# A change to a kernel

A Trainium2 kernel in raw Bass. Each change is traced through the code before it is run; then its result is given, and at the end why.

## The inputs

From the reference program:

~~~python
D_MODEL = 1024
BATCH = 1
SEQ = 1024
DEPTH = 1
GRID_W = 64
N_MEM = 256
HEAD_DIM = 64
NA_HEADS = 8
NA_WIDTH = NA_HEADS * HEAD_DIM
NA_KH = 8
NA_KW = 16
RW_HEADS = 4
RW_WIDTH = RW_HEADS * HEAD_DIM
RW_LORA_W = 64
RW_LORA_A = 64
RW_LORA_G = 128
RW_PROJ = 3 * RW_WIDTH + 2 * RW_LORA_W + 2 * RW_LORA_A + RW_LORA_G
MEM_HEADS = 4
MEM_WIDTH = MEM_HEADS * HEAD_DIM
D_MIX = NA_WIDTH + RW_WIDTH + MEM_WIDTH
P_IN = 3 * NA_WIDTH + RW_PROJ + MEM_WIDTH
MOE_GROUPS = 4
MOE_EXPERTS_PER_GROUP = 4
MOE_EXPERTS = MOE_GROUPS * MOE_EXPERTS_PER_GROUP
MOE_TOP_K = 2
MOE_D_FF = 512
MOE_BLOCK = 128
RMS_EPS = 1e-6
RW_GN_EPS = 64e-5
kernel_name = 'hybrid_natten_rwkv7_hmoe_encoder'
~~~

The reference program's inputs, by name, type and shape:

~~~text
x: float32 [1, 1024, 1024]
mem: float32 [1, 256, 1024]
attn_norm_w: float32 [1, 1024]
w_in: float32 [1, 1024, 2944]
na_q_norm_w: float32 [1, 64]
na_k_norm_w: float32 [1, 64]
na_rpb: float32 [1, 8, 15, 31]
rw_mu_prev: float32 [1, 1152]
rw_mu_next: float32 [1, 1152]
rw_w0: float32 [1, 2, 256]
rw_w2: float32 [1, 2, 64, 256]
rw_a0: float32 [1, 2, 256]
rw_a2: float32 [1, 2, 64, 256]
rw_g2: float32 [1, 128, 256]
rw_k_k: float32 [1, 256]
rw_k_a: float32 [1, 256]
rw_r_k: float32 [1, 4, 64]
rw_ln_w: float32 [1, 256]
rw_ln_b: float32 [1, 256]
mem_norm_w: float32 [1, 1024]
w_mem_kv: float32 [1, 1024, 512]
mem_q_norm_w: float32 [1, 64]
mem_k_norm_w: float32 [1, 64]
w_out: float32 [1, 1024, 1024]
ffn_norm_w: float32 [1, 1024]
moe_w_group: float32 [1, 1024, 4]
moe_b_group: float32 [1, 4]
moe_w_expert: float32 [1, 1024, 16]
moe_b_expert: float32 [1, 16]
moe_w_gate: float32 [1, 16, 1024, 512]
moe_w_up: float32 [1, 16, 1024, 512]
moe_w_down: float32 [1, 16, 512, 1024]
~~~

## The kernel

This version passes the check below. Parts that the changes do not touch are left out, as marked.

~~~python
from contextlib import ExitStack
import math
import concourse.bass as bass
from concourse import mybir
F32 = mybir.dt.float32
I32 = mybir.dt.int32
ALU = mybir.AluOpType
ACT = mybir.ActivationFunctionType
AX = mybir.AxisListType
ds = bass.ds
P = 128
D = 1024
KD = D // P
SEQ = 1024
TT = SEQ // P
NMEM = 256
HD = 64
# ... lines 18 to 21 left out
RW_PAIRS = 2
# ... lines 23 to 25 left out
CHUNK = 64
NCH = SEQ // CHUNK
# ... lines 28 to 66 left out
CCOLS = dict(ident=128, pair_ones=128, ones=128, before=128, fold=64, eps=1, gn_eps=1,
# ... lines 68 to 98 left out
S_R, S_K, S_V, S_LW, S_LA, S_LG = (C_RW + n for n in (0, 2, 4, 6, 7, 8))
S_BONUS = (S_R, S_R + 1)
UNITS = [(d, p) for d in range(2) for p in range(RW_PAIRS)]
HALVES = [(h, half) for h in range(2) for half in range(2)]
SIDE = 32
def step_chunk(i, d):
    return i if d == 0 else NCH - 1 - i
# ... lines 106 to 121 left out
    width, at, skip, run = (KEY_WIDTH[v], 0, KW // 2 - 1, KW) if v == MID else (PITCH, 1, SIDE_Q if v == LEFT else 0, KW + SIDE_Q - 1)
# ... lines 123 to 148 left out
def projection(nc, s):
    with ExitStack() as c:
        def sb(name, shape):
            return c.enter_context(nc.sbuf_tensor("pj_" + name, shape, F32))
        def sem(name):
            return c.enter_context(nc.semaphore("pj_" + name))
        F_B, F_A, F_R, F_K = range(4)
        w = sb("w", [P, 2, KD, P])
        unit = [sb(f"unit{d}", [P, NCH, 4, CHUNK]) for d in range(2)]
        qw = sb("qw", [P, 2])
        spare = sb("spare", [P, 1])
        one = sb("one", [P, 1])
        one_in = sem("one_in")
        keep = sb("keep", [P, RWC])
        ps = c.enter_context(nc.psum_tensor("pj_ps", [P, 2, 2, 512], F32))
# ... lines 164 to 192 left out
        vt = s.proj[:, S_K:S_K + 2, :].rearrange("p n (c v) -> p n c v", v=HD)
# ... lines 194 to 215 left out
        def chunks(ap):
            return ap.rearrange("p (c t) -> p c t", t=CHUNK)
# ... lines 218 to 253 left out
        def _(sp):
# ... lines 255 to 261 left out
            def store_inverses(p):
                sp.wait_ge(finished, p + 1)
                for d, src in enumerate((ti[p], am[p])):
# ... lines 265 to 276 left out
            for t, col in enumerate(ORDER[:PLAIN_TILES]):
# ... lines 278 to 314 left out
        def _(pe):
# ... lines 316 to 328 left out
            def lora_pair(w, rhs, p):
# ... lines 330 to 332 left out
                for half in range(2):
                    for d, dst in enumerate((ps_g[:, half, :], ps_n[:, half * 512:(half + 1) * 512])):
# ... lines 335 to 340 left out
            def couplings(d, p):
# ... lines 342 to 345 left out
                left, right = (F_A, F_B) if d == 0 else (F_B, F_A)
                for ch in range(NCH):
                    q0, q1 = ch % 2 * CHUNK, (ch % 2 + 1) * CHUNK
                    for h in range(2):
                        p0, p1 = h * HD, (h + 1) * HD
                        mm = pe.matmul(ps_g[q0:q1, h, ch // 2 * CHUNK:(ch // 2 + 1) * CHUNK], unit[d][p0:p1, ch, left, :], unit[d][p0:p1, ch, right, :],
                                       start=True, stop=True)
                mm.then_inc(round_done, 1)
            def turn_values(p, part):
                begin()
                for k in range(8):
                    tok = slice((part * 8 + k) * CHUNK, (part * 8 + k + 1) * CHUNK)
                    for h in range(2):
                        p0, p1 = h * HD, (h + 1) * HD
                        mm = pe.matmul(ps_g[p0:p1, h, k * HD:(k + 1) * HD], s.proj[p0:p1, S_V + p, tok], s.ident[p0:p1, p0:p1], start=True, stop=True)
# ... lines 361 to 370 left out
            def memory_keys(j):
                for k in range(KD):
                    mm = pe.matmul(ps[:, 1, 0, j * NMEM:(j + 1) * NMEM], kv_w[:, k, j * P:(j + 1) * P], memT[:, k, :], start=(k == 0), stop=(k == KD - 1))
                mm.then_inc(kv_done, 1)
            def memory_values(m):
                for k in range(KD):
                    mm = pe.matmul(ps[:, 1, 1, m * 256:(m + 1) * 256], memT[:, k, m * P:(m + 1) * P], kv_w[:, k, 256:512], start=(k == 0), stop=(k == KD - 1))
# ... lines 378 to 400 left out
            for t, half in [(0, 0), (1, 0), (0, 1), (1, 1), *((t, half) for t in range(2, C_ALL) for half in range(2))]:
# ... lines 402 to 416 left out
                for n in range(KD):
                    if (t, half, n) in between:
                        turn_rows(MEM_TILES + between[t, half, n])
                    if t < PLAIN_TILES:
                        mm = pe.matmul(ps[:, t % 2, half, :], w_tile(t)[:, n, :], s.hT[:, n, half * 512:(half + 1) * 512],
                                       start=(n == 0), stop=(n == KD - 1))
                    else:
                        b = 2 * (t - PLAIN_TILES) + half
                        mm = pe.matmul(ps[:, t % 2, half, :], s.hT[:, n, b * P:(b + 1) * P], w_v[:, n, :], start=(n == 0), stop=(n == KD - 1))
# ... lines 426 to 460 left out
        def _(act):
# ... lines 462 to 471 left out
            def exponents(d, p):
# ... lines 473 to 475 left out
                act.activation(unit[d][:, :, F_A, :], unit[d][:, :, F_A, :], ACT.Exp, scale=-DECAY)
                act.activation(unit[d][:, :, F_R, :], chunks(incl), ACT.Exp, scale=-DECAY)
                act.activation(s.ec[:, n, :], chunks(cum[d])[:, :, CHUNK - 1], ACT.Exp, scale=-DECAY).then_inc(exped_part, 1)
                act.wait_ge(exped_part, 2 * p + d + 1)
                act.activation(cum[d], incl, ACT.Exp, scale=DECAY).then_inc(exped, 1)
# ... lines 481 to 486 left out
            def gate(p):
                act.wait_ge(round_done, 13 + p)
                act.activation(s.mixT[:, 4 + p, :].rearrange("p (a n) -> p a n", a=2), ps_g[:, :, :], ACT.Copy).then_inc(taken, 1)
            def values(p, part):
                act.wait_ge(round_done, (19 if p else 15) + part)
                for h in range(2):
                    p0, p1 = h * HD, (h + 1) * HD
                    o = act.activation(vt[p0:p1, p, part * 8:(part + 1) * 8, :].rearrange("p c v -> p (c v)"), ps_g[p0:p1, h, :], ACT.Copy)
# ... lines 495 to 497 left out
            for n in range(NORM_TILES):
# ... lines 499 to 503 left out
                act.activation(spare[:, :], s.eps, ACT.Copy)
                act.activation(row_sq, raw[n], ACT.Square, accum_out=row_st[:, n, 0:1]).then_inc(row_sum, 1)
                act.wait_ge(row_sum, n + 1)
                act.activation(row_st[:, n, 1:2], row_st[:, n, 0:1], ACT.Sqrt, bias=s.eps, scale=1.0 / D).then_inc(row_std, 1)
            act.wait_ge(kv_done, 4)
            for m in range(2):
                act.activation(s.mv[:, m, :], ps[:, 1, 1, m * 256:(m + 1) * 256], ACT.Copy).then_inc(values_out, 1)
            for t, col in enumerate(ORDER):
                if item(t) is not None:
# ... lines 513 to 519 left out
                    act.activation(spare[:, :], s.eps, ACT.Copy)
# ... lines 521 to 531 left out
                if item(t) is not None:
# ... lines 533 to 537 left out
                    last = act.activation(std[:, 0:512], ps_n[:, 0:512], ACT.Sqrt, bias=s.eps, scale=1.0 / HD)
                    if ln > 512:
                        for h in range(2):
                            o, p0 = (1 - h) * HD, h * HD
                            last = act.activation(std[p0:p0 + HD, 512:], ps_n[o:o + HD, 512:], ACT.Sqrt, bias=s.eps[p0:p0 + HD, :], scale=1.0 / HD)
# ... lines 543 to 558 left out
                both = ps[:, t % 2, :, :].rearrange("p a b -> p (a b)")
                if t < RW_TILES:
                    act.wait_ge(prepared, 1)
                    act.activation(s.proj[:, col, :], both, ACT.Copy, scale=keep[:, col - C_RW:col - C_RW + 1]).then_inc(out0, 1)
                else:
# ... lines 564 to 568 left out
                    if col < C_K:
                        for R in range(2):
                            o = act.activation(s.proj[:, col, R * 512:(R + 1) * 512].rearrange("p (t r c) -> p r t c", r=SIDE_Q, c=SIDE_Q),
                                               ps[:, t % 2, R, :].rearrange("p (r t c) -> p r t c", r=SIDE_Q, c=SIDE_Q), ACT.Copy)
                        o.then_inc(plain_out, 1)
                    else:
                        act.activation(v_rows[t - PLAIN_TILES] if t >= PLAIN_TILES else s.proj[:, col, :], both, ACT.Copy).then_inc(plain_out, 1)
# ... lines 576 to 597 left out
        def _(dve):
# ... lines 599 to 604 left out
            def shifted(t):
                n = ORDER[t] - C_RW
                src, dst = ps[:, t % 2, :, :].rearrange("p a b -> p (a b)"), s.proj[:, ORDER[t], :]
# ... lines 608 to 626 left out
            def cumulate(d, p):
# ... lines 628 to 634 left out
                else:
                    total = chunks(cum[d])[:, :, CHUNK - 1:CHUNK].to_broadcast([P, NCH, CHUNK])
# ... lines 637 to 655 left out
            def mask(d, p):
# ... lines 657 to 659 left out
                for q in range(4):
                    p0, p1 = q * SIDE, (q + 1) * SIDE
                    out = dt[p0:p1, d * 16:(d + 1) * 16, :].rearrange("p (h k) j -> p h k j", h=2)
                    src = ps_g[p0:p1, :, :].rearrange("p h (k c) -> p h k c", c=CHUNK)[:, :, :, q % 2 * SIDE:(q % 2 + 1) * SIDE]
                    below = s.below[p0:p1, :].unsqueeze(1).unsqueeze(1).to_broadcast([SIDE, 2, 8, SIDE])
# ... lines 665 to 694 left out
            for n in range(1, NORM_TILES):
                norm_rows(n)
                store_rows(n - 1)
                if n == MEM_TILES + 3:
                    dve.wait_ge(kv_done, 2)
                    for j in range(2):
                        dve.tensor_copy(s.mkT[:, j, :], ps[:, 1, 0, j * NMEM:(j + 1) * NMEM]).then_inc(keys_out, 1)
            store_rows(NORM_TILES - 1)
            dve.tensor_copy(s.key_rows[:, :], s.keys)
            for n, name in enumerate(("naq_w", "mq_w")):
# ... lines 705 to 768 left out
HALF_P = P // 2
BASE = [0, 2 * HALF_P]
def attention(nc, s):
    with ExitStack() as c:
        def sb(name, shape):
            return c.enter_context(nc.sbuf_tensor(f"at_{name}", shape, F32))
        def sem(name):
            return c.enter_context(nc.semaphore(f"at_{name}"))
# ... lines 777 to 779 left out
        nothing = sb("nothing", [P, NMEM])
# ... lines 781 to 812 left out
        def values(i):
            return [n for n, (t, R, a) in enumerate(V_TILES) if t == COLUMN_ORDER[i]]
# ... lines 815 to 836 left out
        def _(pool):
# ... lines 838 to 842 left out
            for i, t in enumerate(COLUMN_ORDER):
                for m, n in enumerate(values(i)):
# ... lines 845 to 856 left out
        def _(pe):
            def scores(k):
# ... lines 859 to 861 left out
                for R in range(2):
# ... lines 863 to 865 left out
                    for h in range(2):
                        p0, p1 = h * HALF_P, (h + 1) * HALF_P
                        o0 = slot(R, h) * HALF_P
                        q = s.proj[p0:p1, (C_MQ if mem else C_Q) + j, (R * NQ + t) * HALF_P:(R * NQ + t + 1) * HALF_P]
                        if mem:
                            mm = pe.matmul(ps_s[o0:o0 + HALF_P, k % 2, R, 0:n], q, s.mkT[p0:p1, j, :], start=True, stop=True)
                        else:
                            grid = s.proj[p0:p1, C_K + j, :].rearrange("p (r c) -> p r c", c=GRID_W)
# ... lines 874 to 876 left out
            def turn(k):
                pe.wait_ge(scaled, k + 1)
                pe.wait_ge(pt_ready, k) if k else pe.wait_ge(zeroed, 2)
                for R in range(2):
                    for a in range(pieces(k, R)):
                        o0 = a % 2 * HALF_P
                        for b in range(2):
                            p0, p1 = b * HALF_P, (b + 1) * HALF_P
                            mm = pe.matmul(ps_t[o0:o0 + HALF_P, b, BASE[R] + a // 2 * HALF_P:BASE[R] + (a // 2 + 1) * HALF_P],
                                           pr(k, R)[p0:p1, k % 3, a * HALF_P:(a + 1) * HALF_P], diag[p0:p1, k % 2, R, :], start=True, stop=True)
# ... lines 887 to 917 left out
        def _(dve):
# ... lines 919 to 936 left out
            def scale(k):
# ... lines 938 to 942 left out
                dve.tensor_tensor(diag[:, k % 2, :, :], s.fold.unsqueeze(1).to_broadcast([P, 2, HALF_P]),
                                  inv[:, k % 2, :].unsqueeze(2).to_broadcast([P, 2, HALF_P]), ALU.mult).then_inc(scaled, 1)
            def store(k):
                mem, j, t = STEPS[k]
                dve.wait_ge(summed, k + 1)
                if mem:
                    out = s.mixT[:, 6 + j, :].rearrange("p (R t q) -> p R t q", R=2, t=NQ)[:, :, t, :]
                    dve.tensor_copy(out, ps_o[:, k % 2, 0:P].rearrange("p (R q) -> p R q", R=2)).then_inc(stored, 1)
                else:
                    grid = s.mixT[:, j, :].rearrange("p (R r t c) -> p R r t c", R=2, r=SIDE_Q, t=NQ)[:, :, :, t, :]
                    dve.tensor_copy(grid, ps_o[:, k % 2, 0:P].rearrange("p (R r c) -> p R r c", R=2, r=SIDE_Q)).then_inc(stored, 1)
            for x in range(N + 4):
                if x < N:
                    bias(x)
                if 1 <= x <= N:
                    scale(x - 1)
                if x >= 4:
                    store(x - 4)
        @block.scalar
        def _(act):
            for x in range(N + 2):
                if x < N:
                    for R in range(2):
                        act.wait_ge(biased, 2 * x + R + 1)
                        if x >= 3 and R == 0:
                            act.wait_ge(turned, x - 2)
                        if x == len(MEMORY_STEPS):
                            act.wait_ge(near_zeroed, R + 1)
                        n = keys_of(x, R)
                        act.activation(pr(x, R)[:, x % 3, 0:n], ssb[R][:, x % 2, 0:n], ACT.Exp, bias=nm[:, x % 2, R:R + 1], scale=-1.0,
                                       accum_out=rs[:, x % 3, R:R + 1]).then_inc(exped, 1)
                if x >= 2:
                    k = x - 2
                    act.wait_ge(turned, k + 1)
                    if k >= 2:
                        act.wait_ge(summed, k - 1)
                    cols = BASE[1] + -(-pieces(k, 1) // 2) * HALF_P
                    act.activation(ptb[:, k % 2, :, 0:cols], ps_t[:, :, 0:cols], ACT.Copy).then_inc(pt_ready, 1)
def factors(s, i, d, h, first):
    row = 4 * CHUNK
    return bass.AP(s.p_dram.tensor, ((2 * d * NCH + step_chunk(i, d)) * P + h * HD) * row + first * CHUNK,
                   [[row, HD if first else P], [NCH * P * row, 2], [1, 3 * CHUNK]])
def load_products(sp, s, i):
    for d in range(2):
        straight = s.units[i % 3][:, 2 * d:2 * d + 2, 0:3, :].rearrange("p n f t -> p n (f t)")
        sp.dma_start(straight, factors(s, i, d, 0, 0)).then_inc(s.unit_in[i % 3], 16)
def load_exchanged(pool, s, i):
    for d in range(2):
        for h in range(2):
            exchanged = s.exchanged[i % 3][(1 - h) * HD:(2 - h) * HD, 2 * d:2 * d + 2, 1:4, :].rearrange("p n f t -> p n (f t)")
            pool.dma_start(exchanged, factors(s, i, d, h, 1)).then_inc(s.exchanged_in[i % 3], 16)
def load_inverses(sp, s, i):
    for q, (h, half) in enumerate(HALVES):
        for d in range(2):
            matrix = ((d * 2 + h) * NCH + step_chunk(i, d)) * 2 + half
            src = bass.AP(s.t_dram.tensor, matrix * SIDE * SIDE, [[SIDE, SIDE], [P * SIDE * SIDE, 2], [1, SIDE]])
            sp.dma_start(s.ring[q * SIDE:(q + 1) * SIDE, i % 4, 2 * d:2 * d + 2, half * SIDE:(half + 1) * SIDE], src).then_inc(s.ring_in[i % 4], 16)
def fill_identity(pool, s, i):
    for block in (s.units[i][:, :, 3, :], s.exchanged[i][:, :, 0, :]):
        pool.tensor_copy(block, s.fold.unsqueeze(1).to_broadcast([P, len(UNITS), CHUNK])).then_inc(s.identity_in, 1)
HEADS = [(0, HD), (HD, P)]
ALTERNATE = [2 * (m % 2) + m // 2 for m in range(len(UNITS))]
def solved(d, second):
    half = d if not second else 1 - d
    return half * SIDE, [(h * HD + half * SIDE, h * HD + (half + 1) * SIDE) for h in range(2)]
def scan(nc, s):
    NU = len(UNITS)
    with ExitStack() as c:
        def sb(name, shape):
            return c.enter_context(nc.sbuf_tensor("sc_" + name, shape, F32))
        def sem(name):
            return c.enter_context(nc.semaphore("sc_" + name))
        vt = s.proj[:, S_K:S_K + 2, :].rearrange("p n (c v) -> p n c v", v=HD)
        yb = s.proj[:, 0:2, :].rearrange("p n t -> p (n t)").rearrange("p (c n v) -> p c n v", n=RW_PAIRS, v=HD)
        room = s.wd[0].rearrange("p k n -> p (k n)")
        lm = room[:, 0:12 * NU * HD].rearrange("p (b n f v) -> p b n f v", b=2, n=NU, f=6)
        room = s.wd[1].rearrange("p k n -> p (k n)")
        wu, st, stp, sq = (room[:, a * HD:b * HD] for a, b in ((0, 4 * NU), (4 * NU, 5 * NU), (5 * NU, 6 * NU), (6 * NU, 6 * NU + 4 * RW_PAIRS)))
        wu = wu.rearrange("p (n f v) -> p n f v", n=NU, f=4)
        st, stp = (t.rearrange("p (n v) -> p n v", n=NU) for t in (st, stp))
        sq = s.sq = sq.rearrange("p (b a n v) -> p b a n v", b=2, a=2, n=RW_PAIRS)
        moment = s.moment
        ps = c.enter_context(nc.psum_tensor("sc_ps", [P, 2 * NU, 512], F32))
        MADE = 3 * CHUNK
        W, SOLVED, LOW, Y, STATE = (HD * n for n in range(5))
        prods, masked, pre_scaled, cleared = (sem(n) for n in ("products", "masked", "pre_scaled", "cleared"))
        w_sum, w_out, first_sum, first_out, low_sum, low_out, u_sum, u_out, y_sum, y_out, s_out = (
            sem(n) for n in ("w_sum", "w_out", "first_sum", "first_out", "low_sum", "low_out", "u_sum", "u_out", "y_sum", "y_out", "s_out"))
        y_summed, y_centred, y_squared, y_spread, y_rooted, y_inverted, y_scaled = (
            sem("y_" + n) for n in ("summed", "centred", "squared", "spread", "rooted", "inverted", "scaled"))
        def final_y(i):
            return yb[:, NCH - 1 - i:i + 1:2 * i + 1 - NCH, :, :]
        def made(n):
            bank = NU + 2 * (n % 2)
            return ps[:, bank:bank + 2, n // 2 * MADE:(n // 2 + 1) * MADE]
        nc.all_engine_barrier()
        block = c.enter_context(nc.Block())
        @block.sync
        def _(sp):
            def load_piece(n):
                if n < 2 * len(ATTENTION):
                    k, half = ATTENTION[n // 2], slice(n % 2 * 512, n % 2 * 512 + 512)
                    sp.dma_start(s.w_out[:, k, half], s.inp["w_out"][k * P:(k + 1) * P, half]).then_inc(s.w_out_in, 16)
            for i in range(2, NCH):
                if i >= 3:
                    sp.wait_ge(y_sum, NU * (i - 2))
                load_products(sp, s, i)
                if i >= 4:
                    sp.wait_ge(u_sum, NU * (i - 3))
                load_inverses(sp, s, i)
                load_piece(i - 2)
        @block.gpsimd
        def _(pool):
            fill_identity(pool, s, 2)
            for i in range(2, NCH):
                if i >= 3:
                    pool.wait_ge(prods, NU * (i - 2))
                load_exchanged(pool, s, i)
        @block.tensor
        def _(pe):
            def products(i, turn):
                n = ALTERNATE[turn]
                if turn == 0:
                    pe.wait_ge(s.unit_in[i % 3], 32 * (i // 3 + 1))
                    pe.wait_ge(s.exchanged_in[i % 3], 64 * (i // 3 + 1))
                    if i < 3:
                        pe.wait_ge(s.identity_in, 2 * (i + 1))
                if i or turn >= 2:
                    pe.wait_ge(masked, i * NU + turn - 1)
                straight, exchanged = s.units[i % 3], s.exchanged[i % 3]
                for p0, p1 in HEADS:
                    pe.matmul(made(turn)[p0:p1, 0, :].rearrange("p (f t) -> p f t", f=3), straight[p0:p1, n, 0, :], straight[p0:p1, n, 1:4, :], start=True, stop=True)
                for h, (p0, p1) in enumerate(HEADS):
# ... lines 1076 to 1081 stand in the diff
            for i in range(NCH):
                f, t_inv, b = s.units[i % 3], s.ring[:, i % 4], i % 2
                for turn, n in enumerate(ALTERNATE):
                    (d, p), at = UNITS[n], i * NU + turn
                    ch = step_chunk(i, d)
                    pe.wait_ge(masked, at + 1)
                    pe.wait_ge(s_out, at + 1)
                    if i:
                        pe.wait_ge(y_out, at - NU + 1)
                    for p0, p1 in HEADS:
                        pe.matmul(ps[p0:p1, n, W:W + HD], f[p0:p1, n, 1, :], st[p0:p1, n, :], start=True, stop=False)
                    for p0, p1 in HEADS:
                        mm = pe.matmul(ps[p0:p1, n, W:W + HD], lm[p0:p1, b, n, 4, :], vt[p0:p1, p, ch, :], start=False, stop=True)
                    mm.then_inc(w_sum, 1)
                if i + 1 < NCH:
                    products(i + 1, 0)
                pe.wait_ge(s.ring_in[i % 4], 128 * (i // 4 + 1))
                for turn, n in enumerate(ALTERNATE):
                    at = i * NU + turn
                    pe.wait_ge(w_out, at + 1)
                    c0, rows = solved(UNITS[n][0], False)
                    for p0, p1 in rows:
                        mm = pe.matmul(ps[p0:p1, n, SOLVED:SOLVED + HD], t_inv[p0:p1, n, c0:c0 + SIDE], wu[p0:p1, n, 0, :], start=True, stop=True)
                    mm.then_inc(first_sum, 1)
                if i + 1 < NCH:
                    products(i + 1, 1)
                for turn, n in enumerate(ALTERNATE):
                    at = i * NU + turn
                    pe.wait_ge(first_out, at + 1)
                    c0, outs = solved(UNITS[n][0], True)
                    for (p0, p1), (o0, o1) in zip(solved(UNITS[n][0], False)[1], outs):
                        mm = pe.matmul(ps[o0:o1, n, LOW:LOW + HD], lm[p0:p1, b, n, 0, c0:c0 + SIDE], wu[p0:p1, n, 1, :], start=True, stop=True)
                    mm.then_inc(low_sum, 1)
                if i + 1 < NCH:
                    products(i + 1, 2)
                for turn, n in enumerate(ALTERNATE):
                    at = i * NU + turn
                    pe.wait_ge(low_out, at + 1)
                    c0, rows = solved(UNITS[n][0], True)
                    for p0, p1 in rows:
                        mm = pe.matmul(ps[p0:p1, n, SOLVED:SOLVED + HD], t_inv[p0:p1, n, c0:c0 + SIDE], wu[p0:p1, n, 2, :], start=True, stop=True)
# ... lines 1123 to 1139 stand in the diff
                n, at = ALTERNATE[turn], i * NU + turn
                dve.wait_ge(prods, at + 1)
                if i >= 2:
                    dve.wait_ge(y_sum, at - 2 * NU + 1)
                dve.tensor_tensor(lm[:, i % 2, n, :, :].rearrange("p (m f) c -> p m (f c)", m=2), made(turn),
                                  s.l_mask[UNITS[n][0]].rearrange("p (m x) -> p m x", m=2), ALU.mult).then_inc(masked, 1)
            def centre(i):
                at = i - FINAL + 1
                dve.wait_ge(y_out, NU * (i + 1))
                if at > 3:
                    dve.wait_ge(y_centred, 2 * (at - 3))
                dve.tensor_reduce(moment[:, i % 3, MEAN], final_y(i), AX.X, ALU.add).then_inc(y_summed, 1)
                dve.wait_ge(y_summed, at)
                for side, ch in enumerate((NCH - 1 - i, i)):
                    dve.scalar_tensor_tensor(out=yb[:, ch], in0=moment[:, i % 3, MEAN, side].unsqueeze(2).to_broadcast([P, RW_PAIRS, HD]), scalar=-1.0 / HD,
                                             in1=yb[:, ch], op0=ALU.mult, op1=ALU.add).then_inc(y_centred, 1)
            def spread(i):
                at = i - FINAL + 1
                dve.wait_ge(y_squared, at)
                if at > 3:
                    dve.wait_ge(y_rooted, at - 3)
                dve.tensor_reduce(moment[:, i % 3, VAR], sq[:, i % 2], AX.X, ALU.add).then_inc(y_spread, 1)
            def scale(i):
                at = i - FINAL + 1
                dve.wait_ge(y_rooted, at)
                if at > 3:
                    dve.wait_ge(y_scaled, at - 3)
                dve.reciprocal(moment[:, i % 3, RATE], moment[:, i % 3, ROOT]).then_inc(y_inverted, 1)
                dve.wait_ge(y_inverted, at)
                dve.wait_ge(y_centred, 2 * at)
                dve.tensor_tensor(final_y(i), final_y(i), moment[:, i % 3, RATE].unsqueeze(3).to_broadcast([P, 2, RW_PAIRS, HD]), ALU.mult).then_inc(y_scaled, 1)
            def statistics(i):
                if i - 3 >= FINAL:
                    scale(i - 3)
                if FINAL <= i - 2 < NCH:
                    spread(i - 2)
                if FINAL <= i - 1 < NCH:
                    centre(i - 1)
            dve.memset(ps[:, 0:NU, SOLVED:LOW + HD], 0.0).then_inc(cleared, 1)
            dve.memset(st[:, :, :], 0.0).then_inc(s_out, NU)
            for n in range(NU):
                mask(0, n)
            for i in range(NCH):
                statistics(i)
                if i + 1 < NCH:
                    mask(i + 1, 0)
                    mask(i + 1, 1)
                for turn, n in enumerate(ALTERNATE):
                    at = i * NU + turn
                    dve.wait_ge(low_sum, at + 1)
                    dve.tensor_tensor(wu[:, n, 2, :], ps[:, n, LOW:LOW + HD], wu[:, n, 0, :], ALU.add).then_inc(low_out, 1)
                if i + 1 < NCH:
                    mask(i + 1, 2)
                    mask(i + 1, 3)
                for turn, n in enumerate(ALTERNATE):
                    (d, p), at = UNITS[n], i * NU + turn
                    ch = step_chunk(i, d)
                    dve.wait_ge(y_sum, at + 1)
                    dve.wait_ge(pre_scaled, at + 1)
                    dve.scalar_tensor_tensor(out=st[:, n, :], in0=ps[:, n, STATE:STATE + HD], scalar=s.ec[:, n, ch:ch + 1], in1=stp[:, n, :],
                                             op0=ALU.mult, op1=ALU.add).then_inc(s_out, 1)
                    if i < NCH // 2:
                        dve.tensor_copy(yb[:, ch, p, :], ps[:, n, Y:Y + HD]).then_inc(y_out, 1)
                    else:
                        dve.tensor_tensor(yb[:, ch, p, :], ps[:, n, Y:Y + HD], yb[:, ch, p, :], ALU.add).then_inc(y_out, 1)
        @block.scalar
        def _(act):
            def square(i):
                at = i - FINAL + 1
                act.wait_ge(y_centred, 2 * at)
                if at > 2:
                    act.wait_ge(y_spread, at - 2)
                act.activation(sq[:, i % 2], final_y(i), ACT.Square).then_inc(y_squared, 1)
            def root(i):
                at = i - FINAL + 1
                act.wait_ge(y_spread, at)
                if at > 3:
                    act.wait_ge(y_inverted, at - 3)
                act.activation(moment[:, i % 3, ROOT], moment[:, i % 3, VAR], ACT.Sqrt, bias=s.gn_eps, scale=1.0 / HD).then_inc(y_rooted, 1)
            def statistics(i):
                if FINAL <= i - 2 < NCH:
                    root(i - 2)
                if FINAL <= i - 1 < NCH:
# ... lines 1223 to 1236 stand in the diff
                statistics(i)
MEAN, VAR, ROOT, RATE = range(4)
FINAL = NCH // 2
ATTENTION, RWKV = (0, 1, 2, 3, 6, 7), (4, 5)
EARLY = 2
def out_products(pe, s, t, half, chunks):
    for k in chunks:
        mm = pe.matmul(s.ps_out[:, t % 2, half * 512:(half + 1) * 512], s.mixT[:, k, t * P:(t + 1) * P],
                       s.w_out[:, k, half * 512:(half + 1) * 512], start=(k == ATTENTION[0]), stop=(k == RWKV[-1]))
    return mm
def rwkv_out(nc, s):
    with ExitStack() as c:
        def sem(name):
            return c.enter_context(nc.semaphore("ro_" + name))
        yt = s.proj[:, 10:12, :]
        pair_ps = [c.enter_context(nc.psum_tensor(f"ro_ps{p}", [P, SEQ], F32)) for p in range(RW_PAIRS)]
        turned, stored, bonus, with_v, joined = (sem(n) for n in ("turned", "stored", "bonus", "with_v", "joined"))
        summed, centred, squared, spread, rooted, inverted, scaled = (
            sem(n) for n in ("summed", "centred", "squared", "spread", "rooted", "inverted", "scaled"))
        LAST = NCH - 1
        def final_y(i):
            return yb[:, NCH - 1 - i:i + 1:2 * i + 1 - NCH, :, :]
        block = c.enter_context(nc.Block())
        yb = s.proj[:, 0:2, :].rearrange("p n t -> p (n t)").rearrange("p (c n v) -> p c n v", n=RW_PAIRS, v=HD)
        @block.sync
        def _(sp):
            for k in RWKV:
                sp.dma_start(s.w_out[:, k, :], s.inp["w_out"][k * P:(k + 1) * P, :]).then_inc(s.w_late_in, 16)
            for t in range(TT):
                sp.dma_start(s.x1[:, t, :], s.inp["x"][t * P:(t + 1) * P, :]).then_inc(s.x1_in[t // 2], 16)
        @block.tensor
# ... lines 1268 to 1275 stand in the diff
                for half in range(2):
                    mm = pe.matmul(pair_ps[p][:, half * 512:(half + 1) * 512], s.pair_ones, s.proj[:, S_BONUS[p], half * 512:(half + 1) * 512], start=True, stop=True)
                mm.then_inc(bonus, 1)
            pe.wait_ge(s.w_out_in, 16 * 2 * len(ATTENTION))
            out_products(pe, s, 0, 0, ATTENTION)
            pe.wait_ge(scaled, 3)
            for p in range(RW_PAIRS):
                turn(p)
            out_products(pe, s, 0, 1, ATTENTION)
            bonus_sums(0)
            out_products(pe, s, 1, 0, ATTENTION)
            bonus_sums(1)
            out_products(pe, s, 1, 1, ATTENTION)
        @block.scalar
        def _(act):
            act.wait_ge(centred, 2)
            act.activation(s.sq[:, LAST % 2], final_y(LAST), ACT.Square).then_inc(squared, 1)
            for n, i in enumerate((LAST - 1, LAST)):
                act.wait_ge(spread, n + 1)
                act.activation(s.moment[:, i % 3, ROOT], s.moment[:, i % 3, VAR], ACT.Sqrt, bias=s.gn_eps, scale=1.0 / HD).then_inc(rooted, 1)
            for p in range(RW_PAIRS):
                act.wait_ge(turned, p + 1)
                act.activation(yt[:, p, :], pair_ps[p][:, :], ACT.Identity, scale=s.par("ln_w", 2)[:, p:p + 1], bias=s.par("ln_b", 2)[:, p:p + 1]).then_inc(stored, 1)
        @block.vector
        def _(dve):
            def scale(i, count):
                dve.reciprocal(s.moment[:, i % 3, RATE], s.moment[:, i % 3, ROOT]).then_inc(inverted, 1)
                dve.wait_ge(inverted, count)
                dve.tensor_tensor(final_y(i), final_y(i), s.moment[:, i % 3, RATE].unsqueeze(3).to_broadcast([P, 2, RW_PAIRS, HD]), ALU.mult).then_inc(scaled, 1)
            dve.tensor_reduce(s.moment[:, LAST % 3, MEAN], final_y(LAST), AX.X, ALU.add).then_inc(summed, 1)
            dve.wait_ge(summed, 1)
            for side, ch in enumerate((0, LAST)):
                dve.scalar_tensor_tensor(out=yb[:, ch], in0=s.moment[:, LAST % 3, MEAN, side].unsqueeze(2).to_broadcast([P, RW_PAIRS, HD]), scalar=-1.0 / HD,
                                         in1=yb[:, ch], op0=ALU.mult, op1=ALU.add).then_inc(centred, 1)
            dve.tensor_reduce(s.moment[:, (LAST - 1) % 3, VAR], s.sq[:, (LAST - 1) % 2], AX.X, ALU.add).then_inc(spread, 1)
            scale(LAST - 2, 1)
            dve.wait_ge(squared, 1)
            dve.tensor_reduce(s.moment[:, LAST % 3, VAR], s.sq[:, LAST % 2], AX.X, ALU.add).then_inc(spread, 1)
            dve.wait_ge(rooted, 1)
            scale(LAST - 1, 2)
            dve.wait_ge(rooted, 2)
            dve.wait_ge(centred, 2)
            scale(LAST, 3)
            for p in range(RW_PAIRS):
                v = s.proj[:, S_V + p, :]
                dve.wait_ge(bonus, p + 1)
                dve.tensor_tensor(v, pair_ps[p][:, :], v, ALU.mult).then_inc(with_v, 1)
                dve.wait_ge(with_v, p + 1)
                dve.wait_ge(stored, p + 1)
                dve.tensor_tensor(yt[:, p, :], yt[:, p, :], v, ALU.add).then_inc(joined, 1)
                dve.wait_ge(joined, p + 1)
                dve.tensor_tensor(s.mixT[:, 4 + p, :], yt[:, p, :], s.mixT[:, 4 + p, :], ALU.mult)
def interleaved(row, k):
    return row.rearrange("t (p k) -> t k p", k=k)
def by_run(row, k):
    return row.rearrange("t (k p) -> t k p", k=k)
PAIRS = TT // 2
HALF_K = (range(0, KD // 2), range(KD // 2, KD))
def router_tensors(nc, c):
    def sb(name, shape, dt=F32):
        return c.enter_context(nc.sbuf_tensor("op_" + name, shape, dt))
    t = {n: sb(n, [P, 2]) for n in ("gmax", "gmin", "den", "m1", "m2", "e2")}
    t.update({n: sb(n, [P, 2, 4]) for n in ("t4", "t4b", "goh", "sel")})
    t.update(br=sb("br", [P, NG + NE]), st=sb("st", [P, 2, 4]), lg=sb("lg", [P, TT, NG + NE]), t44=sb("t44", [P, 2, 4, 4]),
             eoh=sb("eoh", [P, 2, 2, 4]), both=sb("both", [P, 2, NE]), rank=sb("rank", [P, 2, NE]), t16=sb("t16", [P, 2, 2, NE]),
             unused=sb("unused", [P, 16, ENTRY], I32), entry=sb("entry", [P, TT, 2, ENTRY], I32), wt=sb("wt", [P, 2, TT]),
             slot=sb("slot", [P, 2, TT], I32))
    return t
def out_projection_router(nc, s):
    with ExitStack() as c:
        def sem(name):
            return s.stage_sems.enter_context(nc.semaphore("op_" + name))
        sq, wf = s.proj[:, 0, :], s.proj[:, 1, :]
        h = s.proj[:, 10:12, :]
        hT = s.proj[:, 12:14, :].rearrange("p a (k t) -> p a k t", k=KD)
        wr = s.proj[:, C_ALL - 1, 0:KD * (NG + NE)].rearrange("p (k n) -> p k n", k=KD)
        spare = s.proj[:, C_ALL - 1, 160:512]
        rate, nearest = (spare[:, n * TT:(n + 1) * TT] for n in range(2))
        slotf = spare[:, 32:48].rearrange("p (k t) -> p k t", k=2)
        places = spare[:, 48:48 + P]
        pick = s.expert_x[:, 0, :].rearrange("p (t n) -> p t n", t=TT)
        br, st, lg, gmax, gmin, den, m1, m2, e2v = (s.op[n] for n in ("br", "st", "lg", "gmax", "gmin", "den", "m1", "m2", "e2"))
        t4, t4b, goh, sel, t44, eoh, both, rank, t16 = (s.op[n] for n in ("t4", "t4b", "goh", "sel", "t44", "eoh", "both", "rank", "t16"))
# ... lines 1359 to 1481 left out
        def _(dve):
# ... lines 1483 to 1596 left out
            def invert(t):
                dve.wait_ge(rooted, t + 1)
                dve.reciprocal(rate[:, t:t + 1], st[:, t % 2, 1:2]).then_inc(inverted, 1)
# ... lines 1600 to 1654 left out
        def _(act):
# ... lines 1656 to 1660 left out
            def square(t):
# ... lines 1662 to 1666 left out
                act.activation(sq[:, :], s.x1[:, t, :], ACT.Square, accum_out=st[:, t % 2, 0:1]).then_inc(summed, 1)
                act.wait_ge(summed, t + 1)
                act.activation(st[:, t % 2, 1:2], st[:, t % 2, 0:1], ACT.Sqrt, bias=s.eps, scale=1.0 / D).then_inc(rooted, 1)
            def copy(q):
                if q >= 2:
                    act.wait_ge(logits, q - 1)
                for part in range(2):
                    act.wait_ge(turned, 2 * q + part + 1)
                    k = slice(HALF_K[part][0], HALF_K[part][-1] + 1)
                    act.activation(hT[:, q % 2, k, :].rearrange("p a b -> p (a b)"), pt[:, k, :].rearrange("p a b -> p (a b)"), ACT.Copy).then_inc(copied, 1)
# ... lines 1677 to 1687 left out
def expert_loads(s, e, g, u, turned="e (p k) f -> e p k f"):
# ... lines 1689 to 1692 left out
    return (load(s.wg[g], "moe_w_gate", turned, s.wg_in[g]), load(s.wu[g], "moe_w_up", turned, s.wu_in[g]),
# ... lines 1694 to 1697 left out
def experts(nc, s):
    with ExitStack() as c:
        def sb(name, shape, dt=F32):
            return c.enter_context(nc.sbuf_tensor("ex_" + name, shape, dt))
        def sem(name):
            return c.enter_context(nc.semaphore("ex_" + name))
# ... lines 1704 to 1731 left out
        py = c.enter_context(nc.psum_tensor("ex_py", [P, 2, 512], F32))
        pyr = c.enter_context(nc.psum_tensor("ex_pyr", [P, 512], F32))
        wg, wu, wd = s.wg, s.wu, s.wd
# ... lines 1735 to 1940 left out
        def _(pe):
# ... lines 1942 to 2018 left out
            for e in range(NE):
# ... lines 2020 to 2040 left out
                for j in range(KD):
# ... lines 2042 to 2045 left out
                    mm = pe.matmul(pu[:, :], xT[:, u, j, :], wu[g][:, j, :], start=(j == 0), stop=(j == KD - 1))
# ... lines 2047 to 2052 left out
                if e >= FIRST_ROOM:
# ... lines 2054 to 2060 left out
                    products(pu, wu[g]).then_inc(upped, 1)
# ... lines 2062 to 2071 left out
            def block_of_rows(b, i, third, turn):
# ... lines 2073 to 2081 left out
                gate_or_up_rows(pu, wu[g]).then_inc(upped, 1)
# ... lines 2083 to 2096 left out
        def _(act):
            def finish(e):
# ... lines 2099 to 2101 left out
                act.activation(hT[:, :, :].rearrange("p a b -> p (a b)"), ph[:, :], ACT.Copy).then_inc(h_copied, 1)
            def finish_room(q):
# ... lines 2104 to 2107 left out
                act.activation(hoT[:, 0:n], ph[:, 0:n], ACT.Copy).then_inc(ho_copied, 1)
# ... lines 2109 to 2136 left out
            def block_of_rows(b, i, third, turn):
# ... lines 2138 to 2142 left out
                act.activation(hoT[:, :], ph[:, 0:256], ACT.Copy).then_inc(ho_copied, 1)
            overflow(act, block_of_rows)
            loads = [act.value_load(s.blk[0:1, 2 * NOV + 1 + u:2 * NOV + 2 + u], min_val=0, max_val=TURNED) for u in range(2)]
            for u in range(2):
                act.wait_ge(wd_in[u], loads[u] * 16 + 16 * (NE // 2))
                act.activation(sg[:, u:u + 1], sg[:, u:u + 1], ACT.Copy)
# ... lines 2149 to 2257 left out
def hybrid_layer(nc, inp, consts, params, out):
# ... lines 2259 to 2269 left out
    s.p_dram = dram("products", (4, NCH, P, 4 * CHUNK))
# ... lines 2271 to 2279 left out
    s.ident, s.pair_ones, s.ones, s.before, s.fold = (const(n) for n in ("ident", "pair_ones", "ones", "before", "fold"))
# ... lines 2281 to 2283 left out
    with top:
# ... lines 2285 to 2299 left out
        s.proj = top.enter_context(nc.sbuf_tensor("proj", [P, C_ALL, SEQ], F32))
        s.units, s.exchanged = ([s.proj[:, t, :].rearrange("p (n f c) -> p n f c", n=len(UNITS), f=4) for t in tiles]
                                for tiles in ((S_LW, S_LA, C_Q + 2), (C_MQ, C_ALL - 1, C_Q + 3)))
        s.ring = s.proj[:, S_LG, :].rearrange("p (u n c) -> p u n c", u=4, n=len(UNITS))
        s.ec = top.enter_context(nc.sbuf_tensor("ec", [P, 4, NCH], F32))
# ... lines 2305 to 2317 left out
        s.count = top.enter_context(nc.sbuf_tensor("count", [P, NE], F32))
# ... lines 2319 to 2322 left out
        wd = top.enter_context(nc.sbuf_tensor("wd", [P, 2, KF, D], F32))
        s.wg = [weights(s.proj[:, 14:18, :]), weights(s.mixT[:, 0:4, :]), weights(s.proj[:, 6:10, :])]
        s.wu = [weights(s.proj[:, 18:22, :]), weights(s.mixT[:, 4:8, :]), weights(s.proj[:, 10:14, :])]
# ... lines 2326 to 2332 left out
        s.w_out = c_mix.enter_context(nc.sbuf_tensor("w_out", [P, KD, D], F32))
# ... lines 2334 to 2349 left out
def constants(np):
# ... lines 2351 to 2358 left out
    put("fold", i % HD == np.arange(HD)[None, :])
    put("eps", RMS_EPS)
    put("gn_eps", GN_EPS)
    row, col = np.arange(P)[:, None] % HD, np.arange(HD)[None, :]
    apart = row // SIDE != col // SIDE
    whole = np.ones((P, 2 * HD), bool)
    for name, before in (("f", lambda a, b: a < b), ("b", lambda a, b: a > b)):
# ... lines 2366 to 2373 left out
    for n, (t, R, a) in enumerate(V_TILES):
# ... lines 2375 to 2380 left out
_INS = ['x', 'mem', 'w_in', 'na_rpb', 'rw_w2', 'rw_a2', 'rw_g2', 'w_mem_kv', 'w_out', 'ffn_norm_w', 'moe_w_group',
# ... lines 2382 to 2410 left out
~~~

## The check

Each version is built for the chip and then run in the instruction-level simulator with its race detector on. The run must end, and the outputs must be finite and agree with the reference within bounds. A version can fail by a data race, a semaphore race, a deadlock, NaN or inf, wrong values, a read of memory that it has not written, or a refusal by the build. The simulator fills memory that was never written with NaN and refuses most reads of bytes that still belong to an earlier tile.

## Change 1, to the kernel above

~~~diff
--- before.py
+++ after.py
@@ -1076,6 +1076,24 @@
                     q0, q1 = HEADS[1 - h]
                     mm = pe.matmul(made(turn)[p0:p1, 1, :].rearrange("p (f t) -> p f t", f=3), exchanged[q0:q1, n, 3, :], exchanged[q0:q1, n, 0:3, :], start=True, stop=True)
                 mm.then_inc(prods, 1)
+            def state(i, turn, m):
+                n = ALTERNATE[turn]
+                d, p = UNITS[n]
+                if m == 0:
+                    pe.wait_ge(u_out, i * NU + turn + 1)
+                right = (wu[:, n, 3, :], vt[:, p, step_chunk(i, d), :])[m]
+                for p0, p1 in HEADS:
+                    pe.matmul(ps[p0:p1, n, STATE:STATE + HD], lm[p0:p1, i % 2, n, 2 + m, :], right[p0:p1, :], start=(m == 0), stop=(m == 1))
+            def output(i, turn, m):
+                n = ALTERNATE[turn]
+                d, p = UNITS[n]
+                left, right = ((s.units[i % 3][:, n, 2, :], st[:, n, :]), (lm[:, i % 2, n, 1, :], wu[:, n, 3, :]),
+                               (lm[:, i % 2, n, 5, :], vt[:, p, step_chunk(i, d), :]))[m]
+                for h, (p0, p1) in enumerate(HEADS):
+                    q0, q1 = HEADS[1 - h]
+                    mm = pe.matmul(ps[q0:q1, n, Y:Y + HD], left[p0:p1, :], right[p0:p1, :], start=(m == 0), stop=(m == 2))
+                if m == 2:
+                    mm.then_inc(y_sum, 1)
             for n in range(NU):
                 products(0, n)
             pe.wait_ge(cleared, 1)
@@ -1123,17 +1141,12 @@
                     mm.then_inc(u_sum, 1)
                 if i + 1 < NCH:
                     products(i + 1, 3)
-                for turn, n in enumerate(ALTERNATE):
-                    (d, p), at = UNITS[n], i * NU + turn
-                    ch = step_chunk(i, d)
-                    pe.wait_ge(u_out, at + 1)
-                    for m, right in enumerate((wu[:, n, 3, :], vt[:, p, ch, :])):
-                        for p0, p1 in HEADS:
-                            pe.matmul(ps[p0:p1, n, STATE:STATE + HD], lm[p0:p1, b, n, 2 + m, :], right[p0:p1, :], start=(m == 0), stop=(m == 1))
-                    for m, (left, right) in enumerate(((f[:, n, 2, :], st[:, n, :]), (lm[:, b, n, 1, :], wu[:, n, 3, :]), (lm[:, b, n, 5, :], vt[:, p, ch, :]))):
-                        for p0, p1 in HEADS:
-                            mm = pe.matmul(ps[p0:p1, n, Y:Y + HD], left[p0:p1, :], right[p0:p1, :], start=(m == 0), stop=(m == 2))
-                    mm.then_inc(y_sum, 1)
+                for turn in range(NU + 1):
+                    for m in range(3):
+                        if turn < NU and m < 2:
+                            state(i, turn, m)
+                        if turn:
+                            output(i, turn - 1, m)
         @block.vector
         def _(dve):
             def mask(i, turn):
@@ -1223,14 +1236,15 @@
                     square(i - 1)
             for i in range(NCH):
                 for turn, n in enumerate(ALTERNATE):
-                    d, at = UNITS[n][0], i * NU + turn
-                    act.wait_ge(s_out, at + 1)
-                    act.activation(stp[:, n, :], st[:, n, :], ACT.Copy, scale=s.ec[:, n, step_chunk(i, d):step_chunk(i, d) + 1]).then_inc(pre_scaled, 1)
-                    act.wait_ge(w_sum, at + 1)
+                    act.wait_ge(w_sum, i * NU + turn + 1)
                     act.activation(wu[:, n, 0, :], ps[:, n, W:W + HD], ACT.Copy).then_inc(w_out, 1)
                 for turn, n in enumerate(ALTERNATE):
                     act.wait_ge(first_sum, i * NU + turn + 1)
                     act.activation(wu[:, n, 1, :], ps[:, n, SOLVED:SOLVED + HD], ACT.Copy, scale=-1.0).then_inc(first_out, 1)
+                for turn, n in enumerate(ALTERNATE):
+                    d, at = UNITS[n][0], i * NU + turn
+                    act.wait_ge(s_out, at + 1)
+                    act.activation(stp[:, n, :], st[:, n, :], ACT.Copy, scale=s.ec[:, n, step_chunk(i, d):step_chunk(i, d) + 1]).then_inc(pre_scaled, 1)
                 for turn, n in enumerate(ALTERNATE):
                     act.wait_ge(u_sum, i * NU + turn + 1)
                     act.activation(wu[:, n, 3, :], ps[:, n, SOLVED:SOLVED + HD], ACT.Copy, scale=-1.0).then_inc(u_out, 1)
@@ -1268,8 +1282,9 @@
         def _(pe):
             def turn(p):
                 for i in range(NCH):
-                    for p0, p1 in HEADS:
-                        mm = pe.matmul(pair_ps[p][p0:p1, i * CHUNK:(i + 1) * CHUNK], yb[p0:p1, i, p, :], s.fold[p0:p1, :], start=True, stop=True)
+                    for h, (p0, p1) in enumerate(HEADS):
+                        q0, q1 = HEADS[1 - h]
+                        mm = pe.matmul(pair_ps[p][p0:p1, i * CHUNK:(i + 1) * CHUNK], yb[q0:q1, i, p, :], s.fold[q0:q1, :], start=True, stop=True)
                 mm.then_inc(turned, 1)
             def bonus_sums(p):
                 pe.wait_ge(stored, p + 1)
~~~

### Trace

1. Hunks in order.
- Hunk 1 adds the PE helpers `state` and `output`. `state` writes `ps[p0:p1, n, STATE:STATE + HD]` and waits on `u_out`. `output` writes `ps[q0:q1, n, Y:Y + HD]` from operands on `p0:p1` and increments `y_sum`.
- Hunk 2 replaces the per-unit STATE-then-Y block by a loop over `turn in range(NU + 1)` that interleaves `state(i, turn, m)` with `output(i, turn - 1, m)`.
- Hunk 3 moves the ScalarE `stp` scaling (wait `s_out`, increment `pre_scaled`) behind the `first_out` loop.
- Hunk 4 makes `turn(p)` in `rwkv_out` read `yb[q0:q1]` and `s.fold[q0:q1]` and write `pair_ps[p][p0:p1]`.

2. Issue order, with NU = 4 and ALTERNATE = [0, 2, 1, 3]; unit n uses bank n. S is state, O is output, written as bank.m:
- turn 0: S0.0, S0.1
- turn 1: S2.0, O0.0, S2.1, O0.1, O0.2
- turn 2: S1.0, O2.0, S1.1, O2.1, O2.2
- turn 3: S3.0, O1.0, S3.1, O1.1, O1.2
- turn 4: O3.0, O3.1, O3.2

Can one `start=True` clear the bits of an open group? The Trainium skill, "PSUM — Partial Sum Buffer", states that a first matmul clears the bits of the whole bank on the quadrants written. In each bank the STATE group is complete before Y starts, and interleaved groups lie in different banks. O0.0 starts partitions 64:128 (h=0) and 0:64 (h=1) separately, and m=1, 2 add on the same partitions. The accumulation is intact.

3. Semaphore counts. `y_sum` still rises once per unit in ALTERNATE order, 4 per i and 64 in total; the last DVE wait is at+1 = 15·4+3+1 = 64. `u_out` waits are 1..4 for i=0 and 61..64 for i=15. `output(i, turn-1)` reads `wu[:, n, 3]` behind the `u_out` wait of the previous turn's `state`. It reads `st` behind the W loop's `pe.wait_ge(s_out, at + 1)`. It overwrites Y behind `pe.wait_ge(y_out, at - NU + 1)`. STATE of unit n is issued before that unit's Y, so `y_sum` covers both, matmuls completing in program order.

4. Engine conflicts on a bank. After `y_sum` reaches at+1, DVE reads bank n while PE works on other banks: after O0.2 the PE touches banks 1, 2, 3 only, until the next W loop waits on `s_out` and `y_out`. ScalarE's read of SOLVED in bank n ends with `u_out`, which `state` waits for before the first write. No cross-engine overlap arises.

5. Row tiles on one bank. The Trainium skill, "PSUM — Partial Sum Buffer", warns that TensorE writes from different row tiles into one bank × quadrant collide and need software synchronisation. The row tile follows the operands' start partition. Old code wrote partitions 0:64 of bank n only from rows 0:64 throughout STATE and Y. New code writes STATE on partitions 0:64 from rows 0:64 and Y on partitions 0:64 from rows 64:128 (h=1, `q0:q1` = 0:64). The question is what separates them.
- Bank 0: S0.1 (rows 0→partitions 0:64, rows 64→partitions 64:128), then the wait `u_out >= i*4+2`, then S2.0 (two matmuls), then O0.0 with h=0: rows 0→partitions 64:128.
- That wait does not imply S0.1 completed: `u_out` at+2 comes from ScalarE after `u_sum` at+2, which precedes all STATE matmuls.
- So no semaphore lies between S0.1 and O0.0; only other matmuls do.

6. Do the matmuls between them give the order? The Trainium skill, "TensorE: Matmul & The Clock Gate", states that matmuls on distinct tiles run concurrently with starts a few ns apart, and start and end in program order. For quadrants 2-3 of bank 0: the writer S0.1 h=1 sits on tile (64,64). Next come S2.0 h=0 on tile (0,0) and S2.0 h=1 on tile (64,64), the same tile with new weights, and then O0.0 h=0 on tile (0,64). S2.0 h=1 reuses the array cells of S0.1 h=1, so it follows it physically, and O0.0 starts after S2.0 h=1 starts. For quadrants 0-1: S0.1 h=0 on (0,0), S2.0 h=0 on (0,0), later O0.0 h=1 on (64,0). The same-tile successor again lies between. Whether that counts as synchronisation for the collision rule, the Trainium skill does not say. It remains a possible conflict, not a certain one.

7. The last unit. Turn 3 ends S3.1, O1.1, O1.2 and turn 4 opens with O3.0. Between S3.1 (tiles (0,0), (64,64), bank 3) and O3.0 (tiles (0,64), (64,0), bank 3) lie four matmuls on tiles (0,64) and (64,0) into bank 1. O3.0 h=0 is third on its tile after S3.1 was issued. O1.1 starts after S3.1 starts and ends after it; O1.2 h=0 follows O1.1 h=0 on the same tile, and O3.0 follows again. The gap is wider than in step 6. In the reverse direction, W of i+1 (rows 0→partitions 0:64) waits on `s_out`/`y_out`, which follow `y_sum`, so that side is closed. The printed `products` writes `made(turn)[p0:p1, 0]` and `[p0:p1, 1]` from opposite row tiles, but into two different banks, so it gives no precedent.

8. Values. `output` now places head h's Y on the partitions of head 1-h, consistently for all three terms and both directions. DVE copies or adds `ps[:, n, Y:Y + HD]` into `yb[:, ch, p, :]` over all 128 partitions. The statistics reduce along the free axis per partition with scalars only (`-1.0 / HD`, `s.gn_eps`), so the swap is harmless. `turn(p)` reads `yb[q0:q1]`, which holds head h, times `s.fold[q0:q1]`, an identity by `i % HD == np.arange(HD)`, into `pair_ps[p][p0:p1]`: head h returns to its own partitions before `ln_w`, `ln_b`. In `turn`, partitions 0:64 are always written from rows 64:128, one row tile per quadrant. The later full `bonus_sums` matmul waits on `stored`. The swap is undone exactly.

9. Moved ScalarE block. Read of `st[:, n]` still waits `s_out >= at+1`; that also covers the overwrite of `stp`, since the DVE instruction that read `stp` increments `s_out`. DVE overwrites `st` after `pre_scaled >= at+1` and `y_sum`. Deadlock? `s_out` at+1 for i=1, turn 0 is 5: four from the memset, one from i=0. It depends only on the earlier chunk. The `wu[:, n, 0]` copy lost the `s_out` wait; `w_sum` at+1 implies it through PE's own wait, and DVE's read of `wu[:, n, 0]` in chunk i-1 raised `low_out`, which PE waited on. DVE's `low_sum` needs `first_out`, issued before the moved block. No cycle exists.

10. Weighing. Counts, accumulation, values and the ScalarE move close. The riskiest new access is O.0 into the bank × quadrant that STATE wrote from the other row tile, with no semaphore between; it is separated by the intervening matmuls in other banks. That separation rests on queue order alone, so a bank conflict is possible but not established. The forecast is a pass, with a PSUM conflict as the main alternative.

Verdict before the run: it passes the check (chance of passing: 62 in 100).

### Result

The version failed with a data race.

~~~text
PsumBankConflict: PSUM bank conflict (core 0): PE WRITE(sc_ps) and the earlier PE WRITE(sc_ps) both use PSUM bank 0, partitions 64-95, and nothing orders them: the earlier instruction is PE instruction #2222 and engine PE is only synchronized with PE instructions through #2210. PSUM collision: two Tensor Engine matmuls from different row tiles (stationary operands at SBUF partitions 64 and 0, tiling mode 64x64) write the same PSUM bank quadrant (partitions 64-127 and 64-127) without ordering. The PE array runs different row tiles of one tiling mode concurrently; on trn2 this is NRT error 1004 (PSUM_COLLISION) at 4 or more fp32 columns per matmul and silently wrong sums at 1-2 columns.
Prior Instruction I-5355 :  PE Matmult out=[dt.float32@sc_ps_set+262400:[[4096, 64], [1, 64]]] in=[dt.float32@proj_set+1521664:[[23552, 64], [1, 64]], dt.float32@wd_set+524480:[[8192, 64], [1, 64]]] start_tensor_calc=False stop_tensor_calc=True tile_size=(64, 64) tile_position=(64, 64) 
Current Instruction I-5359 :  PE Matmult out=[dt.float32@sc_ps_set+262336:[[4096, 64], [1, 64]]] in=[dt.float32@wd_set+5120:[[8192, 64], [1, 64]], dt.float32@proj_set+18560:[[23552, 64], [1, 64]]] start_tensor_calc=True stop_tensor_calc=False tile_size=(64, 64) tile_position=(0, 64) 
~~~

## Trying a fix

Step 5 found it: I-5355, PE #2222, is its S0.1 at tile (64,64); I-5359 is O0.0 at (0,64). PE synchronisation reaches only #2210, so step 6's same-tile spacing does not order them. A completion wait between each unit's `state` and `output` must.

~~~diff
--- before.py
+++ after.py
@@ -1026,5 +1026,5 @@
         MADE = 3 * CHUNK
         W, SOLVED, LOW, Y, STATE = (HD * n for n in range(5))
-        prods, masked, pre_scaled, cleared = (sem(n) for n in ("products", "masked", "pre_scaled", "cleared"))
+        prods, masked, pre_scaled, cleared, state_sum = (sem(n) for n in ("products", "masked", "pre_scaled", "cleared", "state_sum"))
         w_sum, w_out, first_sum, first_out, low_sum, low_out, u_sum, u_out, y_sum, y_out, s_out = (
             sem(n) for n in ("w_sum", "w_out", "first_sum", "first_out", "low_sum", "low_out", "u_sum", "u_out", "y_sum", "y_out", "s_out"))
@@ -1084,8 +1084,12 @@
                 right = (wu[:, n, 3, :], vt[:, p, step_chunk(i, d), :])[m]
                 for p0, p1 in HEADS:
-                    pe.matmul(ps[p0:p1, n, STATE:STATE + HD], lm[p0:p1, i % 2, n, 2 + m, :], right[p0:p1, :], start=(m == 0), stop=(m == 1))
+                    mm = pe.matmul(ps[p0:p1, n, STATE:STATE + HD], lm[p0:p1, i % 2, n, 2 + m, :], right[p0:p1, :], start=(m == 0), stop=(m == 1))
+                if m == 1:
+                    mm.then_inc(state_sum, 1)
             def output(i, turn, m):
                 n = ALTERNATE[turn]
                 d, p = UNITS[n]
+                if m == 0:
+                    pe.wait_ge(state_sum, i * NU + turn + 1)
                 left, right = ((s.units[i % 3][:, n, 2, :], st[:, n, :]), (lm[:, i % 2, n, 1, :], wu[:, n, 3, :]),
                                (lm[:, i % 2, n, 5, :], vt[:, p, step_chunk(i, d), :]))[m]
~~~

Each `output` now waits for its own unit's last STATE matmul, while the other unit's matmuls stay interleaved. `state_sum` rises to 64, and the next unit's increment is issued after the wait, so neither a deadlock nor a semaphore race appears. The return to W is closed by `y_out`, and `rwkv_out` waits for `scaled`. One more semaphore and a hidden conflict in a left-out line are the remaining risks; a pass is likely. Chance of passing: 88 in 100.

The patched version passed the check.

The run confirms that the completion wait clears the conflict and that no second fault shows in the check; the patched version was not run on a chip. The patch cures the fault: all 64 unit steps get the order. It keeps the interleaving and the swapped halves. What it gives up: `output` with m = 0, and the next unit's second STATE step queued behind it, are held until the earlier STATE writes complete.

## Why change 1 failed

The Trainium skill, "PSUM — Partial Sum Buffer", leaves it to software to synchronise different row tiles that write one bank quadrant. The original kernel took STATE and Y from rows `p0:p1` into the same partitions, so that pair needed no wait. Change 1 takes Y from the opposite rows, so two row tiles write each quadrant of the unit's bank, and nothing waits between them.

A chip is exposed too: that page reports its error from 4 fp32 columns on, and these matmuls write 64. The runs shown do not tell whether this spacing collides on every execution.

The trace in hindsight. Step 5 found the exact pair: "no semaphore lies between S0.1 and O0.0". Step 6 then let it go. It assumed that a later matmul on the same tile orders the earlier write: "so it follows it physically". The Trainium skill, "TensorE: Matmul & The Clock Gate", says that one matmul's drain overlaps the next one's fill, so the start of S2.0 does not show that S0.1 has finished writing.

Step 6's "the Trainium skill does not say" was no ground for letting the pair go, since the PSUM page cited in step 5 asks for software synchronisation between row tiles, and the printed loop held no wait on STATE's completion. The missing order could be read from the code, and step 10, which named this access the riskiest, should have forecast the conflict instead of calling it "not established".

Step 7's wider gap is right as a count, but resting on it repeats the error: bank 3 lacks the wait as well. In the patched version `state_sum` covers every unit.

To carry over. When a change alters which SBUF rows a matmul reads or which PSUM partitions it writes, list for each PSUM bank quadrant the row tiles that write it. Between writes from two different row tiles of one tiling mode, require an explicit PE drain or a PE wait that implies the earlier write's completion: on the writer's own semaphore, or on one that follows it, as `y_out` follows `y_sum`. Matmuls issued in between do not replace that wait or drain.
